# A change to a kernel

A Trainium2 kernel in raw Bass. Each change is traced through the code before it is run; then its result is given, and at the end why.

## The inputs

From the reference program:

~~~python
D_MODEL = 1024
BATCH = 1
SEQ = 256
DEPTH = 2
GRID_W = 64
CTX_LEN = 256
N_EVEN = (DEPTH + 1) // 2
N_ODD = DEPTH // 2
N_MOD = 6
A_HEAD_DIM = 64
A_WIDTH = D_MODEL // 2
A_HEADS = A_WIDTH // A_HEAD_DIM
DECAY_RANK = 64
ICLR_RANK = 64
GATE_RANK = 128
DECAY_SCALE = math.exp(-0.5)
GN_EPS = 64e-5
A_PROJ = 3 * A_WIDTH + 2 * DECAY_RANK + 2 * ICLR_RANK + GATE_RANK
A_SPLITS = (A_WIDTH, 2 * A_WIDTH, 3 * A_WIDTH,
            3 * A_WIDTH + DECAY_RANK, 3 * A_WIDTH + 2 * DECAY_RANK,
            3 * A_WIDTH + 2 * DECAY_RANK + ICLR_RANK, 3 * A_WIDTH + 2 * DECAY_RANK + 2 * ICLR_RANK)
B_WIDTH = D_MODEL // 2
B_BLOCK_DIM = 64
B_BLOCKS = B_WIDTH // B_BLOCK_DIM
CONV_W = 4
LRU_C = 8.0
EVEN_PROJ = A_PROJ + 2 * B_WIDTH
EVEN_MIX = A_WIDTH + B_WIDTH
C_QK_DIM = 64
C_V_DIM = 2 * C_QK_DIM
C_HEADS = D_MODEL // C_V_DIM
C_WIDTH = C_HEADS * C_V_DIM
Q_BLOCK = 128
ROPE_BASE = 10000.0
N_KEYS = 128
N_EXPERTS = N_KEYS * N_KEYS
PEER_HEADS = 8
PEER_QDIM = 256
~~~

The reference program's inputs, by name, type and shape:

~~~text
x: float32 [1, 256, 1024]
c: float32 [1, 1024]
ctx: float32 [1, 256, 1024]
c_ctx: float32 [1024]
w_mod: float32 [2, 1024, 6144]
b_mod: float32 [2, 6144]
even_w_in: float32 [1, 1024, 2944]
even_mu: float32 [1, 1920]
even_w_out: float32 [1, 1024, 1024]
rwkv_w0: float32 [1, 2, 512]
rwkv_w_up: float32 [1, 2, 64, 512]
rwkv_a0: float32 [1, 2, 512]
rwkv_a_up: float32 [1, 2, 64, 512]
rwkv_g_up: float32 [1, 128, 512]
rwkv_k_k: float32 [1, 512]
rwkv_k_a: float32 [1, 512]
rwkv_r_k: float32 [1, 8, 64]
rwkv_ln_w: float32 [1, 512]
rwkv_ln_b: float32 [1, 512]
lru_conv_w: float32 [1, 4, 512]
lru_conv_b: float32 [1, 512]
lru_wa: float32 [1, 2, 8, 64, 64]
lru_ba: float32 [1, 2, 512]
lru_wx: float32 [1, 2, 8, 64, 64]
lru_bx: float32 [1, 2, 512]
lru_lam: float32 [1, 2, 512]
attn_w_qkv: float32 [1, 1024, 3072]
attn_q_g: float32 [1, 64]
attn_k_g: float32 [1, 64]
attn_lam_q1: float32 [1, 64]
attn_lam_k1: float32 [1, 64]
attn_lam_q2: float32 [1, 64]
attn_lam_k2: float32 [1, 64]
attn_sub_g: float32 [1, 128]
attn_w_o: float32 [1, 1024, 1024]
peer_w_q: float32 [2, 1024, 2048]
peer_keys: float32 [2, 2, 128, 128]
peer_u: float32 [2, 16384, 1024]
peer_v: float32 [2, 16384, 1024]
~~~

## The kernel

This version passes the check below. Parts that the changes do not touch are left out, as marked.

~~~python
import math
from contextlib import ExitStack
import numpy as np
import concourse.bass as bass
from concourse import mybir
F32 = mybir.dt.float32
U32 = mybir.dt.uint32
ALU = mybir.AluOpType
ACT = mybir.ActivationFunctionType
AX = mybir.AxisListType.X
P = 128
D = 1024
KD = D // P
TILES = 4
TOK = TILES * P
SEG = TOK // 2
HEADS = 8
HD = 64
AW = HEADS * HD
# ... lines 20 to 31 left out
LEVELS = 7
N_EXPERTS = 16384
TOPK = 16
# ... lines 35 to 45 left out
class Phase:
# ... lines 47 to 52 left out
    def sb(self, name, shape, dt=F32):
        return self.stack.enter_context(self.nc.sbuf_tensor(f"{name}_{Phase.made}", shape, dt))
# ... lines 55 to 65 left out
def constants():
# ... lines 67 to 72 left out
    tri = np.stack([np.stack([a, b], 1) for a, b in zip(incl, excl)], 1)
    ends = np.stack([np.stack([centre[0], centre[1]], 1)[:, :, 0], np.stack([centre[1], centre[0]], 1)[:, :, 0]], 1)
    seen = np.stack([np.concatenate([t < j, t <= j], 1), np.concatenate([t > j, t >= j], 1)], 1)
# ... lines 76 to 99 left out
def modulation(nc, a, mod, scol, sel):
    RING = 3
    with Phase(nc) as ph:
# ... lines 103 to 109 left out
        ps = ph.ps
        c_in, sel_in, b_in, scol_zero, scol_done, tanh_done, half_done, silu_done, part_mm, acc_done, sums_mm, row_done, rows_out = ph.sems(
            "c_in", "sel_in", "b_in", "scol_zero", "scol_done", "tanh_done", "half_done", "silu_done", "part_mm", "acc_done", "sums_mm", "row_done", "rows_out")
        w_in = ph.sems(*[f"wmod_in{i}" for i in range(RING)])
        with nc.Block() as block:
# ... lines 115 to 129 left out
            def _(act):
                act.wait_ge(c_in, 16)
                nc.scalar.activation(ctanh[:], cin[:], ACT.Tanh, scale=0.5).then_inc(tanh_done, 1)
                for n in range(MOD_CHUNKS):
# ... lines 134 to 136 left out
                    nc.scalar.activation(acc[:, n % 2], ps[:, n % 2], ACT.Copy).then_inc(acc_done, 1)
            @block.vector
            def _(dve):
# ... lines 140 to 148 left out
                for n in range(MOD_CHUNKS):
                    dve.wait_ge(sums_mm, n + 1)
                    cols = slice(n * 512, (n + 1) * 512)
# ... lines 152 to 154 left out
            def _(pe):
                def add_groups(n):
# ... lines 157 to 159 left out
                    nc.tensor.matmul(ps[0:2, 2 + n % 2], sel[:], acc[:, n % 2], start=True, stop=True).then_inc(sums_mm, 1)
# ... lines 161 to 181 left out
def normalise(nc, ident, X, tiles, mod, layer, shift, scale, hT, h):
    nt = len(tiles)
    with Phase(nc) as ph:
# ... lines 185 to 187 left out
        ps = ph.ps
# ... lines 189 to 191 left out
        with nc.Block() as block:
# ... lines 193 to 198 left out
            def _(act):
                for i, t in enumerate(tiles):
                    if i >= 2:
                        act.wait_ge(ss_done, i - 1)
                    nc.scalar.activation(squares[:, i % 2], X[:, t], ACT.Square, accum_out=ss[:, i:i + 1]).then_inc(ss_done, 1)
                act.wait_ge(mean_done, 1)
                nc.scalar.activation(ss[:], ss[:], ACT.Sqrt).then_inc(std_done, 1)
                for g in range(2 * nt):
                    act.wait_ge(tr_done, g + 1)
                    i, half = g // 2, 4 * (g % 2)
                    nc.scalar.activation(hT[:, half:half + 4, i * P:(i + 1) * P],
                                         ps[:, g % 8].rearrange("p (c t) -> p c t", c=4), ACT.Copy).then_inc(ev_done, 1)
# ... lines 211 to 232 left out
def project_even(nc, a, ident, zT, paR, rkv, kk, low, xb, gateF, wmod, wmod_in):
# ... lines 234 to 238 left out
    with Phase(nc) as ph:
# ... lines 240 to 247 left out
        ps = ph.ps
        turn_mm, turned, ss_done, std_done = ph.sems("turn_mm", "turned", "ss_done", "std_done")
        c_in, mm_done, evac_done, pad_used, own, zero_done = ph.sems(
            "c_in", "mm_done", "evac_done", "pad_used", "prj_dve", "zero_done")
        w_in = ph.sems(*[f"win_in{i}" for i in range(RING)])
        with nc.Block() as block:
            @block.sync
            def _(sp):
                sp.dma_start(mu[:, 0], a["mu"]).then_inc(c_in, 16)
                sp.dma_start(cw[:], a["conv"]).then_inc(c_in, 16)
                sp.dma_start(k_k[:], a["rows"][:, 0]).then_inc(c_in, 16)
# ... lines 259 to 284 left out
            def _(act):
                act.wait_ge(zero_done, 1)
                for c in range(IN_CHUNKS):
                    act.wait_ge(mm_done, c + 1)
                    if c < PADDED:
# ... lines 290 to 292 left out
                        nc.scalar.activation(pads[:, c % PADS, :, 2:2 + SEG], bank, ACT.Copy).then_inc(evac_done, 1)
# ... lines 294 to 296 left out
                    for g in TURNED.get(c, ()):
                        act.wait_ge(turn_mm, g + 1)
                        nc.scalar.activation(rkv[:, g % 3, g // 3], ps[:, 6 + g % 2], ACT.Copy).then_inc(turned, 1)
# ... lines 300 to 303 left out
            def _(dve):
                step = Chain(dve, own)
                nc.vector.memset(pads[:], 0.0).then_inc(zero_done, 1)
                dve.wait_ge(c_in, 48)
# ... lines 308 to 314 left out
                for c in range(IN_CHUNKS):
# ... lines 316 to 329 left out
                    if c < A_CHUNKS:
                        dst = (paR[:, c] if c < 12 else low[:, c - 12]).rearrange("p (s t) -> p s t", s=2)
# ... lines 332 to 336 left out
                    else:
                        q = c - A_CHUNKS
                        dst = xb[:, q].rearrange("p (s t) -> p s t", s=2)
# ... lines 340 to 344 left out
                        nc.vector.scalar_tensor_tensor(dst, pad[:, :, TAPS - 1:TAPS - 1 + SEG], cw[:, q, TAPS - 1:TAPS],
                                                       dst, ALU.mult, ALU.add).then_inc(pad_used, 1)
def rglru(nc, a, xb, gateF, yT, mod, scol, sel, wmod, wmod_in):
    with Phase(nc) as ph:
# ... lines 349 to 361 left out
        rows = ph.sb("rows", [34, 2, 512])
        brow, row = rows[0:2], rows[32:34]
        ps = ph.ps
        scol_zero, scol_ready, part_mm, acc_done, sums_mm, row_done, b0_in, b1_in, row0_out, row1_out = ph.sems(
# ... lines 366 to 368 left out
        c_in, g_in, spx, spe, spl, gate_mm, th_done, la_done, a_done, v_done, m_done, ix_done, own = ph.sems(
            "c_in", "g_in", "sp_abs", "sp_exp", "sp_ln", "gate_mm", "th_done", "la_done", "a_done", "v_done",
            "m_done", "ix_done", "lru_dve")
        with nc.Block() as block:
            @block.sync
            def _(sp):
                sp.dma_start(gcol[:], a["gate_c"]).then_inc(c_in, 16)
# ... lines 376 to 394 left out
            def _(pe):
                def add_groups(n):
# ... lines 397 to 399 left out
                    nc.tensor.matmul(ps[0:2, 6 + n % 2], sel[:], acc[:, n % 2], start=True, stop=True).then_inc(sums_mm, 1)
# ... lines 401 to 424 left out
            def _(act):
# ... lines 426 to 437 left out
                for u in range(8):
# ... lines 439 to 450 left out
                    for n in MOD_AT(u):
                        act.wait_ge(part_mm, 2 * n + 2)
                        if n >= 2:
                            act.wait_ge(sums_mm, n - 1)
                        nc.scalar.activation(acc[:, n % 2], ps[:, 4 + n % 2], ACT.Copy).then_inc(acc_done, 1)
            @block.vector
            def _(dve):
# ... lines 458 to 461 left out
                dve.wait_ge(c_in, 16)
# ... lines 463 to 492 left out
                def mod_row(n):
                    dve.wait_ge(sums_mm, n + 1)
# ... lines 495 to 515 left out
def rwkv_scan(nc, a, ident, low, rkv, kk, O, KT):
    UNITS = [(0, 0), (1, 1), (0, 1), (1, 0), (0, 2), (1, 3), (0, 3), (1, 2)]
    NU = len(UNITS)
    seen_tile = {}
    for n, (_, t) in enumerate(UNITS):
        seen_tile.setdefault(t, n)
    with Phase(nc) as ph:
        tri = ph.sb("tri", [P, 2, 2, P])
        ends_w = ph.sb("ends_w", [P, 2, 2])
        seen = ph.sb("seen", [P, 2, 2 * P])
        level = ph.sb("level", [P, 2, LEVELS, P], U32)
        blocks = ph.sb("blocks", [P, P])
        k_a = ph.sb("k_a", [P, AW])
        up = ph.sb("up", [P, 2, 2, AW])
        lr = ph.sb("lr", [P, 2, 2, TOK])
        lw = ph.sb("lw", [P, AW])
        na = ph.sb("na", [P, AW])
        t1 = ph.sb("t1", [P, AW])
        ex = ph.sb("ex", [P, 3, AW])
        qt = ph.sb("qt", [P, AW])
        rb = ph.sb("rb", [P, AW])
        qb = ph.sb("qb", [P, 2, HEADS, 2, HD])
        bn = ph.sb("bn", [P, 2, AW])
        kb = ph.sb("kb", [P, 2, AW])
# ... lines 540 to 543 left out
        NE = ph.sb("NE", [P, HEADS, 2, P])
        BF = ph.sb("BF", [P, HEADS, 2, P])
        T = ph.sb("T", [P, HEADS, P])
        TT = ph.sb("TT", [P, HEADS, P])
        X = ph.sb("X", [P, HEADS, P])
        WU = ph.sb("WU", [P, 2, AW])
        W, U = WU[:, 0], WU[:, 1]
        RpF = X
        GT = low[:, WD].rearrange("p (a t) -> p a t", a=PAIRS)
        H = low[:, AD, 0:PAIRS * HD].rearrange("p (a v) -> p a v", a=PAIRS)
# ... lines 554 to 563 stand in the diff
        half = lambda h: slice(HD * (h % 2), HD * (h % 2) + HD)
# ... lines 565 to 570 stand in the diff
        wu_bank = lambda g: ps[:, g].rearrange("p (h x d) -> p h x d", h=4, x=2)
        LORA_AT, SUMS_AT, TURN_AT = 1, 3, {4: (0, 1), 5: (2,), 6: (3,)}
# ... lines 573 to 580 stand in the diff
                def lora(n):
                    d, t = UNITS[n]
                    if n >= 1:
                        pe.wait_ge(bv_done, n)
                        pe.wait_ge(seen_done, 8 * n - 6)
                    for g in range(2):
                        nc.tensor.matmul(ps[:, 6 + g], lr[:, g, d, t * P:(t + 1) * P], up[:, g, d],
                                         start=True, stop=True).then_inc(lora_mm, 1)
                def sums(n):
                    d, t = UNITS[n]
                    pe.wait_ge(lora_th, 2 * n + 2)
                    pe.wait_ge(lw_done, n + 1)
                    for g in range(2):
                        nc.tensor.matmul(ps[:, 6 + g], tri[:, d, g], lw[:], start=True, stop=True).then_inc(sums_mm, 1)
                def turn(n, part):
                    d, t = UNITS[n]
                    if 0 in part:
                        pe.wait_ge(exp_done, 3 * n + 3)
                        for p in range(PAIRS):
                            m = nc.tensor.matmul(ps[:, 7, 2 * p:2 * p + 2], lw[:, p * P:(p + 1) * P], ends_w[:, d], start=True, stop=True)
                        m.then_inc(ends_mm, 1)
                    operands = ((qt, q_done), (rb, rb_done), (bn[:, n % 2], bn_done), (kb[:, n % 2], kb_done))
                    for i in part:
                        src, ready = operands[i]
                        if i == 1:
                            pe.wait_ge(ends_done, n + 1)
# ... lines 607 to 609 left out
                        for p in range(PAIRS):
                            m = nc.tensor.transpose(ps[:, 6 + i % 2, p * P:(p + 1) * P], src[:, p * P:(p + 1) * P], ident[:])
                        m.then_inc(tr_mm, 1)
                def scores(n, side, banks, ready, pair):
                    for h in (2 * pair, 2 * pair + 1):
                        i = 2 * (h // 4) + h % 2
                        m = nc.tensor.matmul(ps[:, banks[i], place(h):place(h) + 256], side[half(h), n % 2, pair], qrF[half(h), n % 2, pair],
                                             start=True, stop=True)
                        if pair % 2:
                            m.then_inc(ready, 1)
                def scores_ae(n, pair):
# ... lines 621 to 629 stand in the diff
                    b = n % 2
                    if n == 0:
                        scores_ae(n, 0)
                        scores_ae(n, 1)
                    if n >= 1:
                        pe.wait_ge(g_done, 2 * n)
                    scores_ae(n, 2)
# ... lines 637 to 643 left out
                    for lv in range(LEVELS):
                        if lv == 1:
                            pe.wait_ge(seen_done, 8 * n + 8)
                            for h in range(HEADS):
                                m = nc.tensor.matmul(ps[:, 6, cols(h)], BF[:, h, 0], rkv[:, 2, t, cols(h)], start=True, stop=True)
                            m.then_inc(bv_mm, 1)
                        for g in range(2):
                            if g == 1 and n + 1 < NU:
                                if lv == LORA_AT:
                                    lora(n + 1)
                                if lv == SUMS_AT:
                                    sums(n + 1)
                                if lv in TURN_AT:
                                    turn(n + 1, TURN_AT[lv])
                            if lv:
                                pe.wait_ge(y_done, 2 * (LEVELS * n + lv - 1) + g + 1)
# ... lines 660 to 666 stand in the diff
                            m.then_inc(x_mm, 1)
                            if lv:
                                for h in range(4 * g, 4 * g + 4):
                                    m = nc.tensor.transpose(ps[:, 4 + g, (h % 4) * P:(h % 4) * P + P], T[:, h], ident[:])
                                m.then_inc(tt_mm, 1)
                        if lv:
                            for g in range(2):
                                pe.wait_ge(x_done, 2 * ((LEVELS - 1) * n + lv - 1) + g + 1)
                                pe.wait_ge(tt_done, 2 * ((LEVELS - 1) * n + lv - 1) + g + 1)
                                for h in range(4 * g, 4 * g + 4):
# ... lines 677 to 683 stand in the diff
                    for h in range(HEADS):
                        m = nc.tensor.matmul(ps[:, h // 4, (h % 4) * P:(h % 4) * P + P], TT[:, h],
                                             qb[:, b, h].rearrange("p x d -> p (x d)"), start=True, stop=True)
                    m.then_inc(wu_mm, 1)
                    if n + 1 < NU:
                        scores_ae(n + 1, 0)
                    pe.wait_ge(wu_low, n + 1)
                    pe.wait_ge(wu_high, n + 1)
                    for h in range(HEADS):
                        m = nc.tensor.matmul(ps[half(h), 2, pair_at(h)], W[:, cols(h)], NE[:, h, 1], start=True, stop=True)
                    m.then_inc(r_mm, 1)
                    for p in range(PAIRS):
                        pc = slice(p * P, p * P + P)
                        nc.tensor.matmul(ps[:, 4, pc], W[:, pc], bn[:, b, pc], start=True, stop=True)
                        nc.tensor.matmul(ps[:, 5, pc], kb[:, b, pc], rkv[:, 2, t, pc], start=True, stop=False)
                        m = nc.tensor.matmul(ps[:, 5, pc], bn[:, b, pc], U[:, pc], start=False, stop=True)
# ... lines 700 to 704 left out
                    for p in range(PAIRS):
                        m = nc.tensor.matmul(ps[:, 0, p * HD:p * HD + HD], GT[:, p], S0[:, p], start=True, stop=True)
                    m.then_inc(s_mm, 1)
                    pe.wait_ge(r_done, n + 1)
                    for p in range(PAIRS):
                        two = (2 * p, 2 * p + 1)
                        for h in two:
                            nc.tensor.matmul(ps[half(h), 1, pair_at(h)], rkv[:, 2, t, cols(h)], BF[:, h, 1], start=True, stop=False)
                        for h in two:
                            nc.tensor.matmul(ps[half(h), 1, pair_at(h)], U[:, cols(h)], NE[:, h, 1], start=False, stop=False)
                        for h in two:
                            m = nc.tensor.matmul(ps[half(h), 1, pair_at(h)], S0[half(h), p], RpF[half(h), p], start=False, stop=True)
                    m.then_inc(o_mm, 1)
            @block.scalar
            def _(act):
                def lora(n):
                    act.wait_ge(lora_mm, 2 * n + 1)
                    if n >= 1:
# ... lines 723 to 728 stand in the diff
                def sums(n):
                    if n >= 1:
                        act.wait_ge(qb_done, n)
                    act.wait_ge(sums_mm, 2 * n + 1)
                    nc.scalar.activation(ex[:, 0], ps[:, 6], ACT.Exp).then_inc(exp_done, 1)
                    nc.scalar.activation(ex[:, 1], ps[:, 6], ACT.Exp, scale=-1.0).then_inc(exp_done, 1)
                    act.wait_ge(sums_mm, 2 * n + 2)
                    nc.scalar.activation(ex[:, 2], ps[:, 7], ACT.Exp).then_inc(exp_done, 1)
                def turn(n, part):
                    b = n % 2
                    if 0 in part:
                        act.wait_ge(ends_mm, n + 1)
                        nc.scalar.activation(ends[:, b], ps[:, 7, 0:2 * PAIRS].rearrange("p (a b) -> p a b", b=2), ACT.Exp).then_inc(ends_done, 1)
                    for i in part:
                        act.wait_ge(tr_mm, 4 * n + i + 1)
                        if i < 2:
                            nc.scalar.activation(qrF[:, b, :, i], ps[:, 6 + i].rearrange("p (a t) -> p a t", a=PAIRS), ACT.Copy).then_inc(tr_done, 1)
# ... lines 746 to 752 stand in the diff
                    nc.scalar.activation(lr[rows, 1, d], low[rows, AD], ACT.Copy).then_inc(pre_done, 1)
                lora(0)
                sums(0)
                turn(0, range(4))
                for n, (d, t) in enumerate(UNITS):
                    act.wait_ge(bv_mm, n + 1)
                    nc.scalar.activation(qb[:, n % 2, :, 1], ps[:, 6].rearrange("p (h d) -> p h d", h=HEADS), ACT.Copy).then_inc(bv_done, 1)
                    for lv in range(LEVELS):
                        for g in range(2 if lv else 0):
                            if g == 1 and n + 1 < NU:
                                if lv == LORA_AT:
                                    lora(n + 1)
                                if lv == SUMS_AT:
                                    sums(n + 1)
# ... lines 767 to 774 stand in the diff
                    act.wait_ge(wu_mm, n + 1)
                    nc.scalar.activation(wu_heads(0), wu_bank(0), ACT.Copy).then_inc(wu_low, 1)
            @block.gpsimd
# ... lines 778 to 783 stand in the diff
                    r, k = rkv[:, 0, t], rkv[:, 1, t]
                    pool.wait_ge(lora_th, 2 * n + 2)
# ... lines 786 to 791 stand in the diff
                    step(tt(t1[:], k, t1[:], ALU.subtract))
                    if seen_tile[t] == n:
                        step(nc.gpsimd.tensor_copy(KT[:, t], t1[:]))
                    else:
                        step(tt(KT[:, t], KT[:, t], t1[:], ALU.add))
                    step(tt(na[:], na[:], kk[:, t], ALU.mult))
                    pool.wait_ge(exp_done, 3 * n + 3)
                    if n >= 2:
# ... lines 800 to 832 stand in the diff
                        dve.wait_ge(o_mm, n)
                    for x, src, mm in ((0, NE, ae_mm), (1, BF, bf_mm)):
                        for i in range(4):
                            dve.wait_ge(mm, 4 * n + i + 1)
                            bank = (AE_BANKS, BF_BANKS)[x][i]
                            h = heads_of(i)[0]
                            nc.vector.tensor_tensor(src[:, h:h + 3:2].rearrange("p h a t -> p h (a t)"),
                                                    ps[:, bank].rearrange("p (h t) -> p h t", h=2),
                                                    seen[:, d].unsqueeze(1).broadcast_to([P, 2, 2 * P]), ALU.mult).then_inc(seen_done, 1)
                    dve.wait_ge(init_done, n + 1)
# ... lines 843 to 849 stand in the diff
                                dve.wait_ge(x_mm, 2 * LEVELS * n + g + 1)
# ... lines 851 to 858 stand in the diff
                    nc.vector.tensor_tensor(S0[:], S[:, d], mid, ALU.mult).then_inc(s0_done, 1)
                    dve.wait_ge(wu_mm, n + 1)
                    nc.vector.tensor_copy(wu_heads(1), wu_bank(1)).then_inc(wu_high, 1)
                    dve.wait_ge(r_mm, n + 1)
                    dve.wait_ge(x_done, 2 * (LEVELS - 1) * (n + 1))
                    nc.vector.tensor_tensor(RpF[:, 0:PAIRS], ps[:, 2].rearrange("p (a t) -> p a t", a=PAIRS),
                                            qrF[:, b, :, 1], ALU.add).then_inc(r_done, 1)
                    dve.wait_ge(g_mm, n + 1)
                    step(nc.vector.tensor_tensor(GT, ps[:, 4].rearrange("p (a t) -> p a t", a=PAIRS),
                                                 blocks[:].unsqueeze(1).broadcast_to([P, PAIRS, P]), ALU.mult))
                    nc.vector.tensor_tensor(GT, GT, ident[:].unsqueeze(1).broadcast_to([P, PAIRS, P]), ALU.add).then_inc(g_done, 1)
                    for e in range(2):
                        rows = slice(HD * e, HD * e + HD)
                        ins = nc.vector.tensor_copy(H[rows], ps[rows, 5].rearrange("p (a e v) -> p a e v", a=PAIRS, e=2)[:, :, e])
# ... lines 873 to 877 left out
                    step(nc.vector.tensor_tensor(S[:, d], ps[:, 0, 0:PAIRS * HD].rearrange("p (a v) -> p a v", a=PAIRS), H, ALU.add))
# ... lines 879 to 885 left out
def rwkv_finish(nc, a, ident, low, rkv, O, KT, yT):
    with Phase(nc) as ph:
        rows = ph.sb("rows", [P, 3, AW])
# ... lines 889 to 893 left out
        ps = ph.ps
        c_in, th_done, sg_done, o_mm, g_mm, var_done, std_done, rk_done, bonus_done, y_done, tr_mm, ev_done, own, pool_own = ph.sems(
            "c_in", "th_done", "sg_done", "o_mm", "g_mm", "var_done", "std_done", "rk_done", "bonus_done", "y_done", "tr_mm",
# ... lines 897 to 901 left out
        with nc.Block() as block:
            @block.sync
            def _(sp):
                sp.dma_start(rows[:], a["rows"][:, 2:5]).then_inc(c_in, 16)
                sp.dma_start(g_up[:], a["g_up"]).then_inc(c_in, 16)
            @block.scalar
            def _(act):
# ... lines 909 to 911 left out
                for t in range(TILES):
                    act.wait_ge(tr_mm, t + 1)
                    nc.scalar.activation(yT[:, 0:4, t * P:(t + 1) * P], ps[:, 4 + t].rearrange("p (c t) -> p c t", c=4),
                                         ACT.Copy).then_inc(ev_done, 1)
            @block.gpsimd
            def _(pool):
                step = Chain(pool, pool_own)
                pool.wait_ge(c_in, 32)
                step(nc.gpsimd.tensor_tensor(KT[:], KT[:], rkv[:, 0], ALU.mult))
                nc.gpsimd.tensor_tensor(KT[:], KT[:], row(0), ALU.mult).then_inc(rk_done, 1)
            @block.vector
            def _(dve):
                step = Chain(dve, own)
                tt = nc.vector.tensor_tensor
# ... lines 926 to 933 left out
                nc.vector.tensor_scalar(st[:], st[:], 1.0 / HD, GN_EPS, ALU.mult, ALU.add).then_inc(var_done, 1)
# ... lines 935 to 945 left out
                for t in range(TILES):
                    tt(O[:, t], O[:, t], ps[:, t], ALU.mult).then_inc(y_done, 1)
            @block.tensor
            def _(pe):
# ... lines 950 to 954 left out
                pe.wait_ge(c_in, 32)
                for t in range(TILES):
                    nc.tensor.matmul(ps[:, t], sg[:, t * P:(t + 1) * P], g_up[:], start=True, stop=True).then_inc(g_mm, 1)
                for t in range(TILES):
                    pe.wait_ge(y_done, t + 1)
# ... lines 960 to 962 left out
def project_out(nc, weight, yT, X, tiles, mod, layer):
    with Phase(nc) as ph:
# ... lines 965 to 969 left out
        ps = ph.ps
        parts = [(i, t, n) for i, t in enumerate(tiles) for n in range(2)]
        HALF = len(parts) // 2
        with nc.Block() as block:
# ... lines 974 to 996 left out
            def _(dve):
                dve.wait_ge(g_in, 32)
                for g, (i, t, n) in enumerate(parts):
                    cols = slice(n * 512, (n + 1) * 512)
# ... lines 1001 to 1003 left out
                    nc.vector.tensor_tensor(tmp[:, g % 2], ps[:, g], gate[:, t // 2, cols], ALU.mult).then_inc(ps_read, 1)
                    dve.wait_ge(ps_read, g + 1)
                    nc.vector.tensor_tensor(X[:, t, cols], X[:, t, cols], tmp[:, g % 2], ALU.add).then_inc(added, 1)
def peer_experts(nc, a, layer, ident, tiles, h, hT, scores, X, mod):
    RING, DIAGS, AHEAD = 8, 4, 2
    NT = len(tiles)
    N = NT * P
# ... lines 1011 to 1014 left out
    with Phase(nc) as ph:
# ... lines 1016 to 1031 left out
        ex = ph.sb("ex", [P, TOPK])
# ... lines 1033 to 1042 left out
        ps = ph.ps
        k_in, wq0_in, wq1_in, q_mm, q_done, s_mm, s_done = ph.sems("k_in", "wq0_in", "wq1_in", "q_mm", "q_done", "s_mm", "s_done")
# ... lines 1045 to 1052 left out
        with nc.Block() as block:
            @block.sync
            def _(sp):
# ... lines 1056 to 1058 left out
                sp.dma_start(iota[:], a["c_iota"]).then_inc(c_in, 16)
                for seg in range(2):
                    sp.dma_start(gate[:, seg], row_of(mod, layer, seg, GATE2)).then_inc(c_in, 16)
# ... lines 1062 to 1076 left out
            def _(act):
                by_head = scores[:, 0:HEADS * NT].rearrange("p (t h) s n -> p t h s n", h=HEADS)
                def copy_query(head, m):
# ... lines 1080 to 1084 left out
                    nc.scalar.activation(qT[:, m, t0 * P:N], q_bank(m)[:, t0 * P:N], ACT.Copy).then_inc(q_done, 1)
                def copy_scores(head, m):
                    act.wait_ge(s_mm, head * 2 + m + 1)
                    t0 = first_tile(head)
                    nc.scalar.activation(by_head[:, t0:NT, bass.ds(head, 1), m],
                                         s_bank(m)[:, t0 * P:N].rearrange("p (t h n) -> p t h n", t=NT - t0, h=1),
                                         ACT.Copy).then_inc(s_done, 1)
                def unit(n, head):
                    for j in range(TOPK):
                        if j == EXP_AT:
                            act.wait_ge(max_done, n + 2)
                            nc.scalar.activation(ex[:], best[:], ACT.Exp, bias=nmax[:], accum_out=total[:]).then_inc(exp_done, 1)
# ... lines 1097 to 1102 left out
                def next_h(i):
                    nc.scalar.activation(hcur[:].unsqueeze(1), h[:, bass.ds(i, 1)], ACT.Copy).then_inc(h_ready, 1)
                def tile_end(i, last=False):
# ... lines 1106 to 1111 left out
                    nc.scalar.activation(sums[:].rearrange("p (c n) -> p c n", c=2), ps[:, 0:2], ACT.Copy).then_inc(out_done, 1)
                act.wait_ge(q1_mm, 1)
                nc.scalar.activation(qT[:, :, 0:P], ps[:, 6, 0:2 * P].rearrange("p (m t) -> p m t", m=2), ACT.Copy).then_inc(q1_done, 1)
                act.wait_ge(s1_mm, 1)
                nc.scalar.activation(sc[:], ps[:, 7, 0:2 * P].rearrange("p (m n) -> p m n", m=2), ACT.Copy).then_inc(s1_done, 1)
# ... lines 1117 to 1123 left out
                nc.scalar.activation(ex[:], best[:], ACT.Exp, bias=nmax[:], accum_out=total[:]).then_inc(exp_done, 1)
# ... lines 1125 to 1138 left out
            def _(pe):
                def query(head, m):
                    pe.wait_ge(wq_in[m], head * 16 + 16)
                    if not (isinstance(head, int) and head == 0):
                        pe.wait_ge(q_done, head * 2 + m - 1)
                    cols = slice(first_tile(head) * P, N)
# ... lines 1145 to 1147 left out
                def score(head, m):
                    pe.wait_ge(q_done, head * 2 + m + 1)
# ... lines 1150 to 1195 left out
            def _(dve):
                tt = nc.vector.tensor_tensor
# ... lines 1198 to 1200 left out
                def route_part(step, n, part, scored=None):
# ... lines 1202 to 1236 left out
                    if part == 9:
                        dve.wait_ge(exp_done, n + 1)
# ... lines 1239 to 1247 left out
                dve.wait_ge(c_in, 48)
# ... lines 1249 to 1252 left out
                def unit(i, n, scored=None):
                    dve.sem_clear(route_own)
                    step = Chain(dve, route_own)
                    nc.vector.tensor_copy(wcur[:].unsqueeze(1), weights[:, bass.ds(n, 1)]).then_inc(unit_own, 1)
# ... lines 1257 to 1269 left out
                def add(i):
# ... lines 1271 to 1274 left out
                    tt(X[:, tiles[i]], X[:, tiles[i]], sums[:], ALU.add).then_inc(added, 1)
# ... lines 1276 to 1282 left out
def attention_qkv(nc, a, zT, qk, v):
# ... lines 1284 to 1286 left out
    with Phase(nc) as ph:
# ... lines 1288 to 1290 left out
        t1 = ph.sb("t1", [P, D])
        t2 = ph.sb("t2", [P, D])
        ss = ph.sb("ss", [P, 6, G])
        ps = ph.ps
        c_in, mm_done, ev_done, mean_done, std_done, own = ph.sems("c_in", "mm_done", "ev_done", "mean_done", "std_done", "qkv_dve")
        w_in = ph.sems(*[f"wqkv_in{i}" for i in range(RING)])
        last_of = {c: max(i for i, p in enumerate(parts) if p[0] == c) for c in range(6)}
        with nc.Block() as block:
# ... lines 1299 to 1317 left out
            def _(act):
                for i, (c, t) in enumerate(parts):
                    half = slice(512 * (c % 2), 512 * (c % 2) + 512)
                    dst = v[:, t, half] if c >= 4 else qk[:, 2 + t, half] if c >= 2 else qk[:, t - 2, half]
# ... lines 1322 to 1328 left out
            def _(dve):
                step = Chain(dve, own)
                tt = nc.vector.tensor_tensor
# ... lines 1332 to 1356 left out
def attention(nc, a, ident, qk, v, oT):
    NU = 2 * HEADS
    SCALE = HD ** -0.5
    with Phase(nc) as ph:
# ... lines 1361 to 1375 left out
        ps = ph.ps
        c_in, q_zero, ls_done, lam_exp, tr_mm, tr_done, s_mm, max_done, exp_done, a_done, at_mm, at_done, pv_mm, o_done, var_done, std_done, on_done, ot_mm, ot_done, own = ph.sems(
            "c_in", "q_zero", "ls_done", "lam_exp", "tr_mm", "tr_done", "s_mm", "max_done", "exp_done", "a_done", "at_mm", "at_done",
            "pv_mm", "o_done", "var_done", "std_done", "on_done", "ot_mm", "ot_done", "att_dve")
        blocks = [(i, h) for h in range(HEADS) for i in range(2)] + [(i, h) for h in range(HEADS) for i in range(2, 6)]
        with nc.Block() as block:
# ... lines 1382 to 1430 left out
            def _(act):
                act.wait_ge(ls_done, 1)
                nc.scalar.activation(ls[:], ls[:], ACT.Exp).then_inc(lam_exp, 1)
                for g in range(12):
                    act.wait_ge(tr_mm, g + 1)
                    if g < 4:
                        act.wait_ge(q_zero, 1)
                        for m in range(2):
                            rows = slice(HD * m, HD * m + HD)
# ... lines 1440 to 1469 left out
            def _(dve):
                step = Chain(dve, own)
                tt = nc.vector.tensor_tensor
# ... lines 1473 to 1513 left out
def build(nc, a, out):
    mod = nc.dram_tensor("modulation_rows", [2, 2, 6 * D], F32, kind="Internal").ap()
    with ExitStack() as ctx:
        def sb(stack, name, shape):
            return stack.enter_context(nc.sbuf_tensor(name, shape, F32))
        ident = sb(ctx, "ident", [P, P])
        X = sb(ctx, "X", [P, TILES, D])
# ... lines 1521 to 1526 left out
        with ExitStack() as layer:
            yT = sb(layer, "yT", [P, KD, TOK])
            low = sb(layer, "low", [P, 3, TOK])
            with ExitStack() as mixer:
                rkv = sb(mixer, "rkv", [P, 3, TILES, AW])
                kk = sb(mixer, "kk", [P, TILES, AW])
# ... lines 1533 to 1544 left out
                KT = sb(mixer, "KT", [P, TILES, AW])
# ... lines 1546 to 1590 left out
def arrays(v):
    c = np.ascontiguousarray
    chunks = lambda w, n: c(w.reshape(KD, P, w.shape[-1] // n, n).transpose(2, 1, 0, 3))
    rows = lambda w: c(w.reshape(KD, P, D).transpose(1, 0, 2))
    col = lambda x: c(x.reshape(-1, P).T)
    rep = lambda x: c(np.broadcast_to(x, (P, *x.shape)))
    blocks = np.zeros((P, 2, 4, 2, P), np.float32)
# ... lines 1598 to 1601 left out
    up = np.zeros((P, 2, 2, AW), np.float32)
# ... lines 1603 to 1642 left out
~~~

## The check

Each version is built for the chip and then run in the instruction-level simulator with its race detector on. The run must end, and the outputs must be finite and agree with the reference within bounds. A version can fail by a data race, a semaphore race, a deadlock, NaN or inf, wrong values, a read of memory that it has not written, or a refusal by the build. The simulator fills memory that was never written with NaN and refuses most reads of bytes that still belong to an earlier tile.

## Change 1, to the kernel above

~~~diff
--- before.py
+++ after.py
@@ -554,10 +554,10 @@
         S = ph.sb("S", [P, 2, PAIRS, HD])
         S0 = ph.sb("S0", [P, PAIRS, HD])
         ps = ph.ps
-        (c_in, lr_zero, state_zero, pre_done, lora_mm, lora_th, lw_done, na_done, sums_mm, exp_done, ends_mm, ends_done, q_done, rb_done, bn_done, kb_done, qb_done,
+        (up_in, c_in, lr0_zero, lr1_zero, state_zero, pre_done, lora_mm, lora_th, lw_done, na_done, sums_mm, exp_done, ends_mm, ends_done, q_done, rb_done, bn_done, kb_done, qb_done,
          tr_mm, tr_done, pool_own, dve_own, ae_mm, bf_mm, seen_done, bv_mm, bv_done, init_done, x_mm, x_done, tt_mm, tt_done, y_mm, y_done,
          wu_mm, wu_low, wu_high, r_mm, r_done, g_mm, g_done, s0_done, s_mm, s_done, o_mm, o_done) = ph.sems(
-            "c_in", "lr_zero", "state_zero", "pre_done", "lora_mm", "lora_th", "lw_done", "na_done", "sums_mm", "exp_done", "ends_mm", "ends_done", "q_done", "rb_done",
+            "up_in", "c_in", "lr0_zero", "lr1_zero", "state_zero", "pre_done", "lora_mm", "lora_th", "lw_done", "na_done", "sums_mm", "exp_done", "ends_mm", "ends_done", "q_done", "rb_done",
             "bn_done", "kb_done", "qb_done", "tr_mm", "tr_done", "rwkv_pool", "rwkv_dve", "ae_mm", "bf_mm", "seen_done", "bv_mm", "bv_done",
             "init_done", "x_mm", "x_done", "tt_mm", "tt_done", "y_mm", "y_done", "wu_mm", "wu_low", "wu_high", "r_mm", "r_done", "g_mm",
             "g_done", "s0_done", "s_mm", "s_done", "o_mm", "o_done")
@@ -565,6 +565,7 @@
         cols = lambda h: slice(HD * h, HD * h + HD)
         pair_at = lambda h: slice(P * (h // 2), P * (h // 2) + P)
         heads_of = lambda i: (4 * (i // 2) + i % 2, 4 * (i // 2) + i % 2 + 2)
+        from_, into = (slice(0, HD), slice(HD, P)), (slice(HD, P), slice(0, HD))
         place = lambda h: (h % 4) // 2 * 256
         AE_BANKS, BF_BANKS = (6, 7, 4, 5), (0, 1, 2, 3)
         wu_heads = lambda g: WU[:, :, g * AW // 2:(g + 1) * AW // 2].rearrange("p x (h d) -> p h x d", h=4)
@@ -573,8 +574,9 @@
         with nc.Block() as block:
             @block.sync
             def _(sp):
-                for dst, src in ((tri[:], a["c_tri"]), (ends_w[:], a["c_ends"]), (seen[:], a["c_seen"]), (level[:], a["c_level"]),
-                                 (blocks[:], a["c_blocks"]), (k_a[:], a["rows"][:, 1]), (up[:], a["up"])):
+                sp.dma_start(up[:], a["up"]).then_inc(up_in, 16)
+                for dst, src in ((tri[:], a["c_tri"]), (k_a[:], a["rows"][:, 1]), (ends_w[:], a["c_ends"]), (seen[:], a["c_seen"]),
+                                 (level[:], a["c_level"]), (blocks[:], a["c_blocks"])):
                     sp.dma_start(dst, src).then_inc(c_in, 16)
             @block.tensor
             def _(pe):
@@ -621,9 +623,10 @@
                     if pair < 2:
                         pe.wait_ge(tr_done, 4 * n + 4)
                     scores(n, bF, AE_BANKS, ae_mm, pair)
-                pe.wait_ge(c_in, 16 * 7)
+                pe.wait_ge(up_in, 16)
                 pe.wait_ge(pre_done, 4)
                 lora(0)
+                pe.wait_ge(c_in, 16 * 6)
                 sums(0)
                 turn(0, range(4))
                 for n, (d, t) in enumerate(UNITS):
@@ -660,7 +663,10 @@
                             else:
                                 pe.wait_ge(seen_done, 8 * n + 4)
                             for h in range(4 * g, 4 * g + 4):
-                                if lv:
+                                if lv == LEVELS - 1:
+                                    m = nc.tensor.matmul(ps[into[d], 0, cols(h)], NE[from_[d], h, 0, into[d]], T[from_[d], h, from_[d]],
+                                                         start=True, stop=True)
+                                elif lv:
                                     m = nc.tensor.matmul(ps[:, g, (h % 4) * P:(h % 4) * P + P], NE[:, h, 0], T[:, h], start=True, stop=True)
                                 else:
                                     m = nc.tensor.transpose(ps[:, 4 + g, (h % 4) * P:(h % 4) * P + P], NE[:, h, 0], ident[:])
@@ -677,7 +683,8 @@
                                     if lv < LEVELS - 1:
                                         m = nc.tensor.matmul(ps[:, 2 + g, (h % 4) * P:(h % 4) * P + P], TT[:, h], X[:, h], start=True, stop=True)
                                     else:
-                                        m = nc.tensor.matmul(ps[:, 2 + g, (h % 4) * P:(h % 4) * P + P], X[:, h], TT[:, h], start=True, stop=True)
+                                        m = nc.tensor.matmul(ps[from_[d], 2, cols(h)], X[into[d], h, 0:HD], TT[into[d], h, into[d]],
+                                                             start=True, stop=True)
                                 m.then_inc(y_mm, 1)
                     pe.wait_ge(y_done, 2 * LEVELS * (n + 1))
                     pe.wait_ge(qb_done, n + 1)
@@ -723,6 +730,7 @@
                         act.wait_ge(sums_mm, 2 * n)
                         act.wait_ge(ends_mm, n)
                         act.wait_ge(kb_done, n)
+                        act.wait_ge(bn_done, n)
                     nc.scalar.activation(lw[:], ps[:, 6], ACT.Tanh, scale=0.5).then_inc(lora_th, 1)
                     act.wait_ge(lora_mm, 2 * n + 2)
                     nc.scalar.activation(na[:], ps[:, 7], ACT.Tanh, scale=0.5).then_inc(lora_th, 1)
@@ -746,7 +754,8 @@
                             continue
                         nc.scalar.activation((bF, kF)[i - 2][:, b], ps[:, 4 + i].rearrange("p (a t) -> p a t", a=PAIRS),
                                              ACT.Copy).then_inc(tr_done, 1)
-                act.wait_ge(lr_zero, 3)
+                act.wait_ge(lr0_zero, 1)
+                act.wait_ge(lr1_zero, 1)
                 for d in range(2):
                     rows = slice(HD * d, HD * d + HD)
                     nc.scalar.activation(lr[rows, 0, d], low[rows, WD], ACT.Tanh).then_inc(pre_done, 1)
@@ -767,8 +776,13 @@
                                 if lv in TURN_AT:
                                     turn(n + 1, TURN_AT[lv])
                             act.wait_ge(x_mm, 2 * (LEVELS * n + lv) + g + 1)
-                            nc.scalar.activation(X[:, 4 * g:4 * g + 4], ps[:, g].rearrange("p (h t) -> p h t", h=4),
-                                                 ACT.Copy).then_inc(x_done, 1)
+                            if lv < LEVELS - 1:
+                                nc.scalar.activation(X[:, 4 * g:4 * g + 4], ps[:, g].rearrange("p (h t) -> p h t", h=4),
+                                                     ACT.Copy).then_inc(x_done, 1)
+                            else:
+                                nc.scalar.activation(X[into[d], 4 * g:4 * g + 4, 0:HD],
+                                                     ps[into[d], 0, 4 * HD * g:4 * HD * g + 4 * HD].rearrange("p (h t) -> p h t", h=4),
+                                                     ACT.Copy).then_inc(x_done, 1)
                             act.wait_ge(tt_mm, 2 * ((LEVELS - 1) * n + lv - 1) + g + 1)
                             nc.scalar.activation(TT[:, 4 * g:4 * g + 4], ps[:, 4 + g].rearrange("p (h t) -> p h t", h=4),
                                                  ACT.Copy).then_inc(tt_done, 1)
@@ -778,6 +792,7 @@
             def _(pool):
                 step = Chain(pool, pool_own)
                 tt = nc.gpsimd.tensor_tensor
+                split = lambda x: x.rearrange("p (h d) -> p h d", h=HEADS)
                 def prepare(n):
                     d, t = UNITS[n]
                     b = n % 2
@@ -786,6 +801,13 @@
                     nc.gpsimd.tensor_scalar(lw[:], lw[:], -0.5 * DECAY_SCALE, -0.5 * DECAY_SCALE, ALU.mult, ALU.add).then_inc(lw_done, 1)
                     nc.gpsimd.tensor_scalar(na[:], na[:], -0.5, -0.5, ALU.mult, ALU.add).then_inc(na_done, 1)
                     pool.wait_ge(na_done, n + 1)
+                    if n == 0:
+                        step(tt(bn[:, b], na[:], kk[:, t], ALU.mult))
+                        pool.wait_ge(exp_done, 3)
+                        tt(bn[:, b], bn[:, b], ex[:, 1], ALU.mult).then_inc(bn_done, 1)
+                        tt(qb[:, b, :, 0], split(kk[:, t]), split(ex[:, 2]), ALU.mult).then_inc(qb_done, 1)
+                        pool.wait_ge(kb_done, 1)
+                        return
                     step(nc.gpsimd.tensor_scalar(t1[:], na[:], 1.0, None, ALU.add))
                     step(tt(t1[:], t1[:], k_a[:], ALU.mult))
                     step(tt(t1[:], t1[:], k, ALU.mult))
@@ -800,33 +822,45 @@
                         pool.wait_ge(o_mm, n - 1)
                     if n >= 1:
                         pool.wait_ge(tr_mm, 4 * n)
-                    split = lambda x: x.rearrange("p (h d) -> p h d", h=HEADS)
                     tt(qt[:], kk[:, t], ex[:, 2], ALU.mult).then_inc(q_done, 1)
                     tt(rb[:], r, ex[:, 0], ALU.mult).then_inc(rb_done, 1)
                     tt(bn[:, b], na[:], ex[:, 1], ALU.mult).then_inc(bn_done, 1)
                     tt(kb[:, b], t1[:], ex[:, 1], ALU.mult).then_inc(kb_done, 1)
                     tt(qb[:, b, :, 0], split(kk[:, t]), split(ex[:, 2]), ALU.mult).then_inc(qb_done, 1)
                     pool.wait_ge(kb_done, n + 1)
-                nc.gpsimd.memset(lr[:], 0.0).then_inc(lr_zero, 1)
-                for d in range(2):
-                    pool.wait_ge(lr_zero, d + 1)
-                    nc.gpsimd.memset(lr[HD * (1 - d):HD * (1 - d) + 1, :, d], 1.0).then_inc(lr_zero, 1)
-                pool.wait_ge(lr_zero, 3)
+                step(nc.gpsimd.memset(lr[:, :, 0], 0.0))
+                nc.gpsimd.memset(lr[HD:HD + 1, :, 0], 1.0).then_inc(lr0_zero, 1)
+                pool.wait_ge(lr0_zero, 1)
                 nc.gpsimd.memset(S[:], 0.0).then_inc(state_zero, 1)
                 pool.wait_ge(state_zero, 1)
-                pool.wait_ge(c_in, 16 * 7)
-                prepare(0)
+                pool.wait_ge(c_in, 16 * 6)
                 for n in range(NU):
                     if n >= 1:
                         pool.wait_ge(wu_mm, n)
                     nc.gpsimd.tensor_copy(T[:], ident[:].unsqueeze(1).broadcast_to([P, HEADS, P])).then_inc(init_done, 1)
+                    if n == 0:
+                        prepare(0)
                     if n + 1 < NU:
                         prepare(n + 1)
             @block.vector
             def _(dve):
                 step = Chain(dve, dve_own)
-                dve.wait_ge(c_in, 16 * 7)
+                tt = nc.vector.tensor_tensor
+                step(nc.vector.memset(lr[:, :, 1], 0.0))
+                nc.vector.memset(lr[0:1, :, 1], 1.0).then_inc(lr1_zero, 1)
+                dve.wait_ge(c_in, 16 * 6)
                 dve.wait_ge(state_zero, 1)
+                d, t = UNITS[0]
+                dve.wait_ge(na_done, 1)
+                step(nc.vector.tensor_scalar(t1[:], na[:], 1.0, None, ALU.add))
+                step(tt(t1[:], t1[:], k_a[:], ALU.mult))
+                step(tt(t1[:], t1[:], rkv[:, 1, t], ALU.mult))
+                step(tt(t1[:], rkv[:, 1, t], t1[:], ALU.subtract))
+                dve.wait_ge(exp_done, 3)
+                tt(qt[:], kk[:, t], ex[:, 2], ALU.mult).then_inc(q_done, 1)
+                tt(rb[:], rkv[:, 0, t], ex[:, 0], ALU.mult).then_inc(rb_done, 1)
+                tt(kb[:, 0], t1[:], ex[:, 1], ALU.mult).then_inc(kb_done, 1)
+                step(nc.vector.tensor_copy(KT[:, t], t1[:]))
                 for n, (d, t) in enumerate(UNITS):
                     b = n % 2
                     if n >= 1:
@@ -843,7 +877,6 @@
                     dve.wait_ge(seen_done, 8 * n + 8)
                     for lv in range(LEVELS):
                         mask = level[:, d, lv].unsqueeze(1).broadcast_to([P, 4, P])
-                        maskT = level[:, 1 - d, lv].unsqueeze(1).broadcast_to([P, 4, P])
                         for g in range(2):
                             hs = slice(4 * g, 4 * g + 4)
                             if lv == 0:
@@ -851,8 +884,12 @@
                                 nc.vector.copy_predicated(T[:, hs], mask, ps[:, 4 + g].rearrange("p (h t) -> p h t", h=4)).then_inc(y_done, 1)
                                 continue
                             dve.wait_ge(y_mm, 2 * ((LEVELS - 1) * n + lv - 1) + g + 1)
-                            into, where = (T, mask) if lv < LEVELS - 1 else (TT, maskT)
-                            nc.vector.copy_predicated(into[:, hs], where, ps[:, 2 + g].rearrange("p (h t) -> p h t", h=4)).then_inc(y_done, 1)
+                            if lv < LEVELS - 1:
+                                nc.vector.copy_predicated(T[:, hs], mask, ps[:, 2 + g].rearrange("p (h t) -> p h t", h=4)).then_inc(y_done, 1)
+                            else:
+                                nc.vector.tensor_copy(TT[from_[d], hs, into[d]],
+                                                      ps[from_[d], 2, 4 * HD * g:4 * HD * g + 4 * HD].rearrange("p (h t) -> p h t", h=4)
+                                                      ).then_inc(y_done, 1)
                     mid = ends[:, b, :, 0:1].broadcast_to([P, PAIRS, HD])
                     tail = ends[:, b, :, 1:2].broadcast_to([P, PAIRS, HD])
                     dve.wait_ge(ends_done, n + 1)
~~~

### Trace

1. Hunks in order.
   - Semaphores: `lr_zero` becomes `lr0_zero` and `lr1_zero`; `up_in` is new.
   - Slices `from_`/`into` are added.
   - Constants: `up` loads on `up_in`, six others on `c_in`. PE waits `up_in` 16, then `c_in` 96 after `lora(0)`.
   - PE last level: the X product goes to bank 0 for both g, and the Y product to bank 2 for both g, 64x64 per head.
   - ACT: `lora` also waits `bn_done`; the `lr` waits are split; the last X copy reads bank 0.
   - Pool: `prepare(0)` is shortened, `lr` direction 0 is set here, and T is filled before `prepare(0)`.
   - DVE: `lr` direction 1 is set here, and t1, qt, rb, kb, KT are made for n=0.
   - DVE last level: `maskT` goes; a `tensor_copy` from bank 2 fills part of TT.

2. Names and counts. The tuple begins `up_in, c_in, lr0_zero, lr1_zero, state_zero, pre_done`, and the strings follow the same order. That is 19 + 16 + 12 = 47 semaphores, against the 256 on the core, of which some are reserved. The `c_in` list is tri, k_a, ends_w, seen, level, blocks: 6 x 16 = 96, the value PE, Pool and DVE wait for. `lora(0)` reads only `lr` and `up`, and `up_in` 16 is the full count of one DMA.

3. Does `lr` keep its contents? The old loop wrote 1.0 to row 64 for d=0 and row 0 for d=1. Now Pool writes `lr[HD:HD + 1, :, 0]` and DVE writes `lr[0:1, :, 1]`, each after a stepped memset of its own half. ACT waits for both semaphores at 1 before filling the live rows. Contents match, and each wait has one producer.

4. Can the start deadlock? Pool needs `c_in`, fills T, then waits `lora_th` 2. ACT supplies that after PE's `lora(0)`, which needs `pre_done` 4; ACT reaches that through `lr0_zero` and `lr1_zero`. DVE issues `lr1_zero` before any wait on another engine. Pool then raises `lw_done` and `na_done` to 1. PE `sums(0)` follows, then `exp_done` 3, which releases both the Pool and DVE products. Pool's final `kb_done` 1 comes from DVE, which never waits for Pool's bn. No cycle is present.

5. Values for n=0. Pool makes `bn = na*kk`, then times `ex[:, 1]`, as before but without changing na. DVE makes `t1 = k - (na+1)*k_a*k` from the untouched na, then kb, and KT at tile 0. The first KT use of tile 0 is n=0, so a copy is right. `split` and DVE's `tt` are defined before use.

6. Who may overwrite na, ex, t1 early?
   - na: ACT `lora(1)` waits `kb_done` 1, past DVE's read, and `bn_done` 1, past Pool's.
   - ex: `sums(1)` waits `qb_done` 1 for Pool. DVE's reads ended by `kb_done` 1, already waited for in `lora(1)`; `q_done` and `rb_done` also gate the transposes ACT waited on.
   - t1: DVE's KT copy follows `kb_done`, so that wait does not protect it. However, Pool's `prepare(1)` needs `lora_th` 4, hence PE `lora(1)`, whose `pe.wait_ge(seen_done, 8 * n - 6)` is 2. DVE raises it after the stepped KT copy, so the overwrite is ordered.

7. Do DVE and Pool increments of `q_done`, `rb_done`, `kb_done` mix? Pool's second increments lie behind `pool.wait_ge(kb_done, 1)`, and DVE's kb comes after its qt and rb on a strict FIFO. The first PE waits for 1 can be met only by DVE's increments.

8. Last-level algebra, d=0: from is rows 0:64, into is 64:128. Seen keeps t<j, so NE has earlier keys on partitions and later queries on columns. The old X is `NE.T @ T`; the needed block is rows 64:128, columns 0:64, that is `NE[0:64, h, 0, 64:128].T @ T[0:64, h, 0:64]`. The new operands are exactly these, with M=64 and output partitions 64:128. Y transposed is `X[64:128, h, 0:64].T @ TT[64:128, h, 64:128]`, placed in `TT[0:64, hs, 64:128]`. For d=1 the halves swap. ACT stores X at columns 0:64, where PE reads it. The mask construction is left out; seven doubling levels end in the whole 64-block.

9. Operand legality. Contraction partitions agree for both inputs (0:64, or 64:128), and outputs start at 0 or 64. Each fp32 run of 64 columns stays in one bank. DVE's copy has one PSUM input and an SBUF output. The removed local assignment to `into` in DVE no longer shadows the outer tuple.

10. PSUM banks at lv=6, X product. Previously g=0 used bank 0 and g=1 bank 1. Now `ps[into[d], 0, cols(h)]` puts h 0..3 in columns 0:256 and h 4..7 in 256:512, the same bank and same 64 partitions. For n=0, PE increments `x_mm` to 13 after g=0. ACT waits 2*6+0+1 = 13 and reads bank 0, columns 0:256. What holds PE's g=1 writes until that read ends?

11. PE's instructions in between: T transposes into bank 4; `turn(1, (3,))` into bank 7; then `pe.wait_ge(y_done, 2 * (LEVELS * n + lv - 1) + g + 1)`, which is 12. That is DVE's lv=5 work and does not depend on ACT's lv=6 read. Lines 607 to 609 inside `turn` are left out; ACT performs its own part 3 only after the g=0 copies, but part 3's transpose must precede that evacuation. In the last unit, n=7, `turn` is not called at all, so no unseen line can help: `x_done` 2*(6*7+5)+1 = 95 is waited for only after both g products. The write and the read are unordered.

12. The Y product repeats it. PE writes `ps[from_[d], 2, cols(h)]` for g=0 and raises `y_mm`; DVE then reads bank 2, columns 0:256. PE's g=1 waits `x_done` and `tt_done` from ACT, not `y_done`, and writes columns 256:512 of the same bank and quadrants. ACT's g=1 copies may delay PE, but they are not ordered after the DVE read.

13. Does disjointness of columns help? The Trainium skill's PSUM page says two engines on one bank x quadrant collide even at disjoint columns, that hardware does not arbitrate, and that guarding must be by bank x quadrant. The scan otherwise signals per finished bank: `scores` increments only when `pair % 2`, and `wu_mm` comes after all heads.

14. Remaining places. The wu matmuls reuse banks 0 and 1 after all `x_done` and `y_done` 14(n+1). TT's DVE write follows ACT's full copy through `tt_done` and `y_mm`. RpF over X waits `r_mm`, later on PE than the Y reads. These are ordered.

15. Weighing. Start-up rearrangement and block algebra hold. The fault is in steps 10 to 12: PE writes one half of bank 0 (then bank 2) with no wait on the reader of the other half. The forecast is a PSUM bank conflict at the first unit's last level. The doubt is whether the detector judges by bank or by bytes, since the bytes are disjoint and intervening transposes may separate the accesses in time.

Verdict before the run: it fails with a data race (chance of passing: 36 in 100).

### Result

The version failed with a data race.

~~~text
PsumBankConflict: PSUM bank conflict (core 0): PE WRITE(psum_6) and the earlier Activation READ(psum_6) both use PSUM bank 0, partitions 64-95, and nothing orders them: the earlier instruction is Activation instruction #169 and engine PE is only synchronized with Activation instructions through #168.
Prior Instruction I-4407 : ACT Activation wait:S[x_mm_6]>=13 out=[dt.float32@X_6_set+65536:[[1024, 64], [128, 4], [1, 64]]] in=[dt.float32@psum_6_set+262144:[[4096, 64], [1, 256]], 0, 1, 0] func=ActivationFunctionType.Copy  update:S[x_done_6]++1
Current Instruction I-2028 :  PE Matmult wait:S[y_done_6]>=12 out=[dt.float32@psum_6_set+262400:[[4096, 64], [1, 64]]] in=[dt.float32@T_6_set+512:[[1024, 64], [1, 64]], dt.float32@NE_6_set+1088:[[2048, 64], [1, 64]]] start_tensor_calc=True stop_tensor_calc=True tile_size=(64, 64) tile_position=(0, 64) 
~~~

## Trying a fix

Step 10 found this fault, and step 12 its twin in bank 2. I-4407, waiting `x_mm` 13, reads from 262144; I-2028, waiting only `y_done` 12, writes from 262400, which is head 4, column 256 of bank 0. Separate banks per g need only the order that existing waits already give.

~~~diff
--- before.py
+++ after.py
@@ -665,5 +665,5 @@
                             for h in range(4 * g, 4 * g + 4):
                                 if lv == LEVELS - 1:
-                                    m = nc.tensor.matmul(ps[into[d], 0, cols(h)], NE[from_[d], h, 0, into[d]], T[from_[d], h, from_[d]],
+                                    m = nc.tensor.matmul(ps[into[d], g, cols(h % 4)], NE[from_[d], h, 0, into[d]], T[from_[d], h, from_[d]],
                                                          start=True, stop=True)
                                 elif lv:
@@ -684,5 +684,5 @@
                                         m = nc.tensor.matmul(ps[:, 2 + g, (h % 4) * P:(h % 4) * P + P], TT[:, h], X[:, h], start=True, stop=True)
                                     else:
-                                        m = nc.tensor.matmul(ps[from_[d], 2, cols(h)], X[into[d], h, 0:HD], TT[into[d], h, into[d]],
+                                        m = nc.tensor.matmul(ps[from_[d], 2 + g, cols(h % 4)], X[into[d], h, 0:HD], TT[into[d], h, into[d]],
                                                              start=True, stop=True)
                                 m.then_inc(y_mm, 1)
@@ -782,5 +782,5 @@
                             else:
                                 nc.scalar.activation(X[into[d], 4 * g:4 * g + 4, 0:HD],
-                                                     ps[into[d], 0, 4 * HD * g:4 * HD * g + 4 * HD].rearrange("p (h t) -> p h t", h=4),
+                                                     ps[into[d], g, 0:4 * HD].rearrange("p (h t) -> p h t", h=4),
                                                      ACT.Copy).then_inc(x_done, 1)
                             act.wait_ge(tt_mm, 2 * ((LEVELS - 1) * n + lv - 1) + g + 1)
@@ -889,5 +889,5 @@
                             else:
                                 nc.vector.tensor_copy(TT[from_[d], hs, into[d]],
-                                                      ps[from_[d], 2, 4 * HD * g:4 * HD * g + 4 * HD].rearrange("p (h t) -> p h t", h=4)
+                                                      ps[from_[d], 2 + g, 0:4 * HD].rearrange("p (h t) -> p h t", h=4)
                                                       ).then_inc(y_done, 1)
                     mid = ends[:, b, :, 0:1].broadcast_to([P, PAIRS, HD])
~~~

The g=1 products now use banks 1 and 3. Level 5's ACT reads of bank g and DVE reads of bank 2 + g are already waited for through `x_done` and `y_done`, and the wu products follow all `y_done`. Each reader takes columns 0:256, matching `cols(h % 4)`. No count or space changes. The remaining risk is a hidden fault after the first unit's last level, such as a wrong block for d=1; it seems small. Chance of passing: 88 in 100.

The patched version passed the check.

The run confirms that one bank per g removes the reported conflict, with the change's 64x64 products and start-up intact; the patched version was not run on a chip. The patch cures the fault and adds no wait, so PE's second group can still overlap the first group's reader. It gives up only the packing into banks 0 and 2. The bank 2 hunks were not tested alone. The printed lines show no further place to mend.

## Why change 1 failed

The rule that decides the case, from the Trainium skill's PSUM page and the message, is that unordered accesses by two engines conflict within one bank and 32-partition quadrant. Before the change, `ps[:, g]` and `ps[:, 2 + g]` kept the half being written in another bank.

A chip could be harmed too: the skill page reports PSUM_COLLISION and wrong reads even at disjoint columns. Whether these two instructions overlap in time on a chip was not run.

The trace in hindsight. Steps 10 and 11 decided it, and both hold. Step 15's doubt, "whether the detector judges by bank or by bytes", is settled: by bank, here naming partitions 64-95. The pass of the patched version supports the block algebra of step 8, whose "seven doubling levels" rested on left-out mask lines, and the start-up order of steps 4 to 7 in the simulator. Step 12's conflict in the Y product was never reported by a run; it is likely real, and the patched version removes it with `2 + g`.

To carry over. When smaller matmul outputs are packed so that two separately signalled groups share a PSUM bank and quadrant, check that the second group's write and the first group's reader are ordered, by a wait on either side, or give each group its own bank; disjoint columns do not order them.
